# A change to a kernel

A Trainium2 kernel in Tile. Each change is traced through the code before it is run; then its result is given, and at the end why.

## The inputs

From the reference program:

~~~python
D_MODEL = 1024
BATCH = 1
SEQ = 256
DEPTH = 2
DEC_BATCH = 1
DEC_SEQ = 512
PAST_LEN = 128
N_HEADS = 8
N_KV_HEADS = 2
HEAD_DIM = 128
GROUP = N_HEADS // N_KV_HEADS
ATTN_W = N_HEADS * HEAD_DIM
KV_W = N_KV_HEADS * HEAD_DIM
Q_BLOCK = 128
ROPE_THETA = 10000.0
ROPE_AXIS_DIM = HEAD_DIM // 2
GRID_W = 64
D_CONV = 1024
CONV_K = 31
N_BRANCH = 2
D_FF = -(-8 * D_MODEL // (3 * 256)) * 256
EPS = 1e-6
D_IN = ATTN_W + 2 * KV_W + 2 * D_CONV + N_BRANCH * D_MODEL
kernel_name = "hybrid_conv_axial_gqa_encoder"
_drawn_inputs = setup_inputs
def setup_inputs(seed: int = 0) -> dict:
    key = jax.random.key(seed)
    ks = jax.random.split(key, 20)
    f32 = jnp.float32
    def nrm(k, shape, scale):
        return jax.random.normal(k, shape, f32) * scale
    def gain(k, shape):
        return 1.0 + 0.02 * jax.random.normal(k, shape, f32)
    return {
        "x_prompt": nrm(ks[0], (BATCH, SEQ, D_MODEL), 1.0),
        "x_sample": nrm(ks[1], (DEC_BATCH, DEC_SEQ, D_MODEL), 1.0),
        "g_mix": gain(ks[2], (DEPTH, D_MODEL)),
        "w_in": nrm(ks[3], (DEPTH, D_MODEL, D_IN), D_MODEL ** -0.5),
        "g_q": gain(ks[4], (DEPTH, HEAD_DIM)),
        "g_k": gain(ks[5], (DEPTH, HEAD_DIM)),
        "w_dw": nrm(ks[6], (DEPTH, CONV_K, D_CONV), CONV_K ** -0.5),
        "b_dw": nrm(ks[7], (DEPTH, D_CONV), 0.02),
        "ln_g": gain(ks[8], (DEPTH, D_CONV)),
        "ln_b": nrm(ks[9], (DEPTH, D_CONV), 0.02),
        "w_pw": nrm(ks[10], (DEPTH, D_CONV, D_MODEL), D_CONV ** -0.5),
        "b_gate": nrm(ks[11], (DEPTH, N_BRANCH * D_MODEL), 0.02),
        "w_out": nrm(ks[12], (DEPTH, D_MODEL, D_MODEL), D_MODEL ** -0.5),
        "g_ffn": gain(ks[13], (DEPTH, D_MODEL)),
        "w_gu": nrm(ks[14], (DEPTH, D_MODEL, 2 * D_FF), D_MODEL ** -0.5),
        "w_down": nrm(ks[15], (DEPTH, D_FF, D_MODEL), D_FF ** -0.5),
        "g_final": gain(ks[16], (D_MODEL,)),
    }
def setup_inputs(seed=0):
    import zlib
    import numpy as np
    out = dict(_drawn_inputs(seed))
    spreads = {}
    factors = {'g_mix': 4.723,
     'g_q': 8.0,
     'g_k': 8.0,
     'b_dw': 2.964,
     'ln_g': 4.964,
     'ln_b': 5.701,
     'b_gate': 8.0,
     'g_ffn': 2.757,
     'g_final': 2.861}
    for name, (base, spread) in spreads.items():
        noise = np.random.default_rng([zlib.crc32(name.encode()), seed]).standard_normal(out[name].shape)
        drawn = base * np.exp(spread * noise) if base else spread * noise
        out[name] = __import__('jax').numpy.asarray(drawn.astype(out[name].dtype))
    for name, factor in factors.items():
        out[name] = (out[name] * factor).astype(out[name].dtype)
    return out
~~~

## The kernel

This version passes the check below. Parts that the changes do not touch are left out, as marked.

~~~python
import heapq
from collections import deque
from contextlib import ExitStack
import numpy as np
import concourse.bacc as bacc
import concourse.bass as bass
import concourse.tile as tile
from concourse import mybir
from concourse.bass_utils import run_bass_kernel_spmd
from concourse.masks import make_identity
F32 = mybir.dt.float32
F32R = mybir.dt.float32r
# ... lines 13 to 16 left out
P = 128
D = 1024
KC = D // P
NP, NS = 256, 512
T = NP + NS
NT = T // P
L = 2
H, KV, HD = 8, 2, 128
GROUP = H // KV
CK = 31
PAD = CK // 2
DFF = 2816
NFF = DFF // P
EPS = 1e-6
GRID_W = 64
# ... lines 32 to 37 stand in the diff
V_GMIX, V_GFFN, V_GFIN, V_BDW, V_LNG, V_LNB, V_BGATE, V_WDW = 0, 8, 16, 24, 32, 40, 48, 64
VEC = V_WDW + CK * KC
W_QB, W_KB, W_VB = 0, H * HD, H * HD + KV * HD
W_U = W_VB + KV * HD
class Clock:
    def __init__(self):
        self.now = 0.0
        self.heap = []
        self.seq = 0
        self.dve = 0.0
        self.chains = [deque() for _ in range(3)]
        self.turn = 0
        self.waiting = deque()
        self.pump = lambda: None
    def at(self, dt, fn):
        heapq.heappush(self.heap, (self.now + dt, self.seq, fn))
        self.seq += 1
    def later(self, dt, fn):
        once = Once(fn)
        self.at(dt, once)
# ... lines 58 to 64 left out
    def tap(self):
        for c in self.chains[:2]:
            if not c and self.waiting:
                c.extend(self.waiting.popleft())
# ... lines 69 to 78 left out
    def force(self, y):
        while (y.normed is None or y.normed.fn is not None) and (self.heap or self.left()):
            if not self.tap():
                t, _, fn = heapq.heappop(self.heap)
                self.now = max(self.now, t)
                fn()
    def drain(self):
        while self.heap or self.left():
            while self.heap:
                t, _, fn = heapq.heappop(self.heap)
# ... lines 89 to 94 left out
class Vector:
    def __init__(self, engine, clock):
        self.engine, self.clock = engine, clock
# ... lines 98 to 106 left out
class Once:
    def __init__(self, fn):
        self.fn = fn
# ... lines 110 to 115 left out
class Ready:
    def need(self, p):
        pass
def trunk(tc, x_in, x_tok, w_a, w_qkv, w_pw, w_out, w_gu, w_down, vecs, gqk, rope, y_out):
    nc = tc.nc
    clock = Clock()
    vector = Vector(nc.vector, clock)
    with ExitStack() as ctx:
        cst = ctx.enter_context(tc.tile_pool(name="cst", bufs=1))
        wpool = ctx.enter_context(tc.tile_pool(name="wpool", bufs=1))
# ... lines 126 to 133 left out
            return upool.tile([P, CONV_N], dtype, name=name, tag="U", bufs=N_U)
        def U(name, dtype=F32):
            return UC(name, dtype)[:, :T]
        def Z(name, n=ZP):
            return wpool.tile([P, n], F32, name=name, tag="z", bufs=N_Z)
        def HT(name, dtype=F32, n=512):
            return upool.tile([P, n], dtype, name=name, tag="H", bufs=N_H)
        def XP(name, shape=(P, D), dtype=F32):
            return wpool.tile(list(shape), dtype, name=name, tag="xp", bufs=N_XP)
        def X(name, j):
            return XP(name)[:, :T] if j < N_XP else U(name)
        def PS(name):
            return psum.tile([P, 512], F32, name=name, tag="s", bufs=8)
        def S(name, n):
            return spool.tile([P, n], F32, name=name, tag="small", bufs=24)
        def vcol(l, base, j):
            return vec[:, l * VEC + base + j: l * VEC + base + j + 1]
        def mm(out, lhsT, rhs, start, stop, us=None):
            nc.tensor.matmul(out, lhsT, rhs, start=start, stop=stop)
            clock.now += us or out.shape[-1] / 2400.0
        def turn(out, in_):
            nc.tensor.transpose(out, in_, ident)
            clock.now += 0.109
        def act(out, in_, func=AF.Copy, **kw):
            nc.scalar.activation(out, in_, func, **kw)
        def sub_lo(engine, lo, x, hi):
            engine.tensor_tensor(lo, x, hi.bitcast(F32), op=ALU.subtract)
# ... lines 161 to 209 stand in the diff
                return w.out
# ... lines 211 to 217 stand in the diff
            def __getitem__(self, i):
                return weights.get(self.srcs[i])
            def free(self, *idx):
                for i in idx or range(len(self.srcs)):
                    weights.free(self.srcs[i])
        class Stream:
            def __init__(self):
# ... lines 225 to 233 stand in the diff
                        return False
                    self.ws = self.blocks[self.n][0]
                    self.gen = self.blocks[self.n][1](self.ws)
                    self.n += 1
                start = clock.now
                try:
                    next(self.gen)
                except StopIteration:
                    self.gen = None
                    self.ws.free()
                self.work += clock.now - start
                clock.tick()
                return True
            def run(self, end, stop=None):
                while self.work < end:
                    if stop is not None and self.done(stop):
                        return
                    if not self.step():
                        return
            def done(self, key):
                i = self.index[key]
                return self.n > i + 1 or (self.n == i + 1 and self.gen is None)
            def until(self, key):
                while not self.done(key):
                    self.step()
        weights = Weights()
        stream = Stream()
        clock.pump = weights.pump
        PASSES = ((0, 0), (0, 1), (1, 0))
        class Wide:
            def __init__(self, name):
                self.name, self.t = name, {}
            def cols(self, k, b, s):
                n = SPLITS[s][1]
                if s not in self.t:
                    self.t[s] = [wpool.tile([P, KC * n], F32R, name=f"{self.name}{v}{s}", tag=f"Q{s}", bufs=2)
                                 for v in "hl"]
                return self.t[s][b][:, k * n:(k + 1) * n]
            def cut(self, k, b, i):
                s, e = (0, i) if i < 2 else (1, i - 2)
# ... lines 274 to 283 stand in the diff
                for p, (a, b) in enumerate(PASSES):
                    mm(ps[:, :n], w[a][:, k * P:(k + 1) * P], hT.cols(k, b, s),
                       k == 0 and p == 0, k == KC - 1 and p == 2)
                if k % per == per - 1 and k < KC - 1:
                    yield
            yield
            return ps
        def proj_two(ws, hT, s, names):
            t0, n = SPLITS[s]
            ps = [PS(name) for name in names]
            for k in range(KC):
                for w, o in zip(ws, ps):
                    for p, (a, b) in enumerate(PASSES):
                        mm(o[:, :n], w[a][:, k * P:(k + 1) * P], hT.cols(k, b, s),
                           k == 0 and p == 0, k == KC - 1 and p == 2)
                if k % 2 and k < KC - 1:
                    yield
            yield
            return ps
        def proj_b(ws, hT, i, name):
            ps = PS(name)
            for k in range(KC):
                wk = slice((k % 4) * 256, (k % 4 + 1) * 256)
                for p, (a, b) in enumerate(PASSES):
                    mm(ps[:, :256], hT.cut(k, b, i), ws[k // 4][a][:, wk],
                       k == 0 and p == 0, k == KC - 1 and p == 2)
                if k == 3:
                    yield
# ... lines 312 to 320 stand in the diff
                t0, n = self.parts[p]
                sl = slice(t0, t0 + n)
                if j == 0:
                    act(self.ss[:, sl], self.x[j][:, sl], AF.Square)
                else:
                    sq = HT(f"{self.name}sq{j}_{p}")[:, :n]
                    if pool:
                        nc.gpsimd.tensor_tensor(sq, self.x[j][:, sl], self.x[j][:, sl], op=ALU.mult)
                    else:
                        act(sq, self.x[j][:, sl], AF.Square)
                    for f in self.jobs[p]:
                        f()
                    engine = nc.gpsimd if p and j in ADD_POOL else vector
                    self.jobs[p].append(Once(lambda: engine.tensor_tensor(
                        self.ss[:, sl], self.ss[:, sl], sq, op=ALU.add)))
                if j == KC - 1:
                    clock.at(N_ACC, self.jobs[p][-1])
                    self.finish(p)
            def finish(self, p):
                t0, n = self.parts[p]
                m = n // P
                vs, rb = S(f"{self.name}vs{p}", m), HT(f"{self.name}rb{p}")[:, :n]
                rstd = []
                def var():
                    ps = PS(f"{self.name}var{p}")
                    for i in range(m):
                        mm(ps[:, 2 * i:2 * i + 2], self.ss[:, t0 + i * P:t0 + (i + 1) * P], ones[:, 0:2], True, True, 0.1)
                    vector.tensor_copy(vs, ps[:, :2 * m].rearrange("p (i c) -> p i c", c=2)[:, :, 0])
                    rsqrt(vs, vs, 1.0, EPS)
                def spread():
                    vector.tensor_copy(rb.rearrange("p (i c) -> p i c", c=P),
                                       vs.rearrange("p (i c) -> p i c", c=1).broadcast_to([P, m, P]))
                def flip():
# ... lines 354 to 377 stand in the diff
                if getattr(y, which) is None:
                    setattr(y, which, Wide(name))
                h = getattr(y, which)
                act(h.cols(j, 0, p), t)
                return lambda: sub_lo(nc.gpsimd if j % 4 in LO_POOL[p] else vector, h.cols(j, 1, p), t, h.cols(j, 0, p))
            return out
        def layer_blocks(l):
# ... lines 385 to 391 stand in the diff
            y.nm = nm
            def tables():
                y.tabs = []
                gqk_sb = HT(nm("gqk"))
                rope_sb = XP(nm("rope"), (P, 2, 512))
                nc.sync.dma_start(gqk_sb, gqk)
                nc.sync.dma_start(rope_sb, rope.rearrange("a p c -> p a c"))
                clock.at(3.0, lambda: table_products(gqk_sb, rope_sb))
            def table_products(gqk_sb, rope_sb):
                for w in range(2):
# ... lines 402 to 406 left out
                    nc.gpsimd.tensor_tensor(tab[:, 0], cosb, gb, op=ALU.mult)
                    for a in range(2):
                        for f in range(2):
                            d0, s0 = a * 64 + f * 32, a * 64 + (1 - f) * 32
                            gs = g[:, s0:s0 + 32].rearrange("p (o c) -> p o c", o=1).broadcast_to([P, 4, 32])
                            nc.gpsimd.tensor_tensor(tab[:, 1, :, d0:d0 + 32], sinb[:, :, d0:d0 + 32], gs, op=ALU.mult)
                    y.tabs.append(tab)
            y.tables = tables
            def rope_body(w, name, done):
                def body(ws):
# ... lines 417 to 421 left out
                    def rotate(i, ps):
                        pos = i if i < 2 else i - 2
                        tt = HT(f"{name}t{i}")
                        raw, t2 = tt[:, 0:256], tt[:, 256:512]
# ... lines 426 to 450 left out
                    def flip(h):
                        def f():
                            for job in pre:
                                job()
                            hi, lo = outs[h] = (U(f"{name}Thi{h}", F32R), U(f"{name}Tlo{h}", F32R))
                            tps, sls = [], [slice(b * 384, (b + 1) * 384) for b in range(2)]
                            for b in range(2):
                                tps.append(PS(f"{name}T{h}_{b}")[:, :384])
                                for i in range(3):
                                    turn(tps[b][:, i * P:(i + 1) * P],
                                         holders[b][:, i * 256 + h * HD:i * 256 + (h + 1) * HD])
                            for b in range(2):
                                act(hi[:, sls[b]], tps[b])
                            for b in range(2):
                                sub_lo(vector, lo[:, sls[b]], tps[b], hi[:, sls[b]])
# ... lines 466 to 482 left out
            def set_q(g):
                def done(outs, rr, f):
                    y.q[g], y.srq[g] = (outs, f), rr
                return done
            def v_body(ws):
                y.v = [(U(nm(f"vhi{h}"), F32R), U(nm(f"vlo{h}"), F32R)) for h in range(KV)]
                for i in range(NT):
                    y.norm.need(0 if i < 2 else 1)
                    ps = yield from proj_b(ws, y.hT, i, nm(f"v{i}"))
                    sl = slice(i * P, (i + 1) * P)
# ... lines 493 to 496 left out
            def conv(j, z):
# ... lines 498 to 502 left out
                    def f():
                        vector.scalar_tensor_tensor(y.y[j], z[:, k:k + CONV_N], wcol(k), y.y[j],
                                                    op0=ALU.mult, op1=ALU.add)
# ... lines 506 to 510 left out
                def add():
                    if y.ysum is None:
                        y.ysum = XP(nm("ysum"))[:, :CONV_N]
                        nc.gpsimd.tensor_copy(y.ysum, y.y[j])
                    else:
                        nc.gpsimd.tensor_tensor(y.ysum, y.ysum, y.y[j], op=ALU.add)
                    y.convs += 1
                    if y.convs == KC:
                        clock.at(LN_AFTER, lambda: channel_norm(y))
                taps = [tap(k) for k in range(1, CK - 1)] + [last]
                clock.waiting.append([first] + taps)
            def ag_half(j, ws, w0, s, part):
# ... lines 523 to 533 left out
                if l in TWO_AG and (j, s) == (0, 0):
                    pg, pa = yield from proj_two([ws[w0], ws[w0 + 1]], y.hT, s, [nm(f"ug{j}_{s}"), nm(f"ua{j}_{s}")])
                    act(sg[:, t0:t0 + n], pg[:, :n])
                else:
                    pg = yield from proj_a(ws[w0], y.hT, s, nm(f"ug{j}_{s}"))
# ... lines 539 to 553 left out
            def ag_body(*js):
                def body(ws):
                    parts = [{} for _ in js]
# ... lines 557 to 562 left out
            def gl_body(idx):
                def body(ws):
# ... lines 565 to 567 left out
                    for s, (t0, n) in enumerate(SPLITS):
                        pg = yield from proj_a(ws[0], y.hT, s, nm(f"gl{idx}_{s}"))
# ... lines 570 to 580 left out
            for b in FILL:
                kind, _, n = b.partition(":")
# ... lines 583 to 590 left out
                else:
                    g = {"k": 0, "v": 1, "q": 2 + n}[kind]
                    body = {"k": lambda: rope_body(1, nm("k"), set_k), "v": lambda: v_body,
                            "q": lambda: rope_body(0, nm(f"q{n}"), set_q(n))}[kind]()
                    stream.add([key], nm(f"wqkv{g}"), [w_qkv[l, g, k] for k in range(2)], body)
            def pw_gate(j, mj, gj, pcs, t0, n):
                sl = slice(t0, t0 + n)
                def gate():
# ... lines 599 to 604 left out
                    hi, lo = y.mT[-1]
# ... lines 606 to 608 left out
            def pw_body(*js):
                def body(ws):
# ... lines 611 to 615 left out
                    pcs, parts = {}, {}
                    for s in range(2):
                        if s == 0 and len(js) > 1:
                            two = yield from proj_two([ws[e] for e in range(2)], y.zT, s, [nm(f"c{j}_{s}") for j in js])
                            pcs.update({(j, s): ps for j, ps in zip(js, two)})
                            continue
                        for e, j in enumerate(js):
# ... lines 623 to 625 left out
                            if s == (0 if apart else 1):
                                parts[j] = U(nm(f"mj{j}")), U(nm(f"gj{j}"))
                                nc.sync.dma_start(parts[j][1], g_dram[l][j])
                                nc.sync.dma_start(parts[j][0], m_dram[l][j])
                            pcs[j, s] = yield from proj_a(ws[e], y.zT, s, nm(f"c{j}_{s}"))
                            if s == 1:
                                ws.free(e)
                            if apart:
                                pw_gate(j, *parts[j], [(s, pcs.pop((j, s)))], *SPLITS[s])
                            elif s == 1:
                                pw_gate(j, *parts[j], [(r, pcs.pop((j, r))) for r in range(2)], 0, T)
# ... lines 637 to 642 stand in the diff
                        for f in y.gates:
                            f()
# ... lines 645 to 655 stand in the diff
                            if s == 1:
                                ws.free(e)
# ... lines 658 to 694 stand in the diff
                def body(ws):
                    parts = LAST if last and l == L - 1 else SPLITS
                    norm = None
                    if last and l < L - 1:
                        nxt = layers[l + 1]
                        norm = nxt.norm = Norm(nxt.nm("n1"), y.xs, lambda j: vcol(l + 1, V_GMIX, j), parts,
                                               split_into(nxt, "hT", nxt.nm("h1")))
                    elif last:
                        norm = Norm("nf", y.xs, lambda j: vcol(l, V_GFIN, j), parts, give, place=True)
                    end = len(parts) - 1
                    chunks = range(2 * len(cs))
                    order = [(chunks, j, p) for j in range(KC) for p in range(len(parts))]
                    if last:
                        order = [(es, j, p) for p in range(len(parts))
                                 for es in ((chunks,) if p and l == L - 1 else (chunks[:2], chunks[2:])) for j in range(KC)]
                    for es, j, p in order:
                        t0, n = parts[p]
                        ps = PS(nm(f"d{cs[0] + es[0]}_{j}_{p}"))
                        for e in es:
                            for q, (a, b) in enumerate(PASSES):
                                mm(ps[:, :n], ws[e][a][:, j * P:(j + 1) * P], y.acts[cs[0] + e][b][:, t0:t0 + n],
                                   e == es[0] and q == 0, e == es[-1] and q == 2)
                        yield
                        xs = y.xs[j][:, t0:t0 + n]
                        vector.tensor_tensor(xs, ps[:, :n], xs, op=ALU.add)
                        if p == end and j == KC - 1:
                            ws.free(*es)
                        if not last or es[-1] != chunks[-1]:
                            continue
                        norm.add(j, p)
                        if l < L - 1 and p == end:
                            nc.sync.dma_start(x_dram[j], y.xs[j])
                    for c in cs:
                        y.acts.pop(c), y.acts.pop(c + 1)
                return body
            def give(j, p, t):
                t0, n = LAST[p]
# ... lines 732 to 739 stand in the diff
            add_gu(0, 1)
            for c in range(2, NFF, 2):
                add_gu(c)
                if c < NFF - 2:
                    add_down(c - 2)
                add_gu(c + 1)
            add_down(NFF - 4, NFF - 2)
            return y
        def sigmoids(y):
            for i, (_, f) in enumerate(y.sig):
                f(SIG_FIRST + SIG_EACH * i)
            y.sig.clear()
        def flush(y):
            if len(y.sig) >= SIG_MAX or (any(ag for ag, _ in y.sig) and clock.left() < SIG_LEFT):
                sigmoids(y)
        def attention(y):
            l, nm = y.l, y.nm
            probs, pairs, jobs, outs = {}, {}, {}, []
# ... lines 758 to 788 left out
            def flip(n):
# ... lines 790 to 793 left out
                hi, lo = pairs[n // 2]
# ... lines 795 to 806 left out
            def values(m):
# ... lines 808 to 811 left out
                hi, lo = pairs.pop(m)
# ... lines 813 to 826 left out
                def out():
                    vector.tensor_tensor(mh, av[:, :256], y.sga[h][:, ts], op=ALU.mult)
                    nc.sync.dma_start(m_dram[l][h][:, ts], mh)
                    if t == 4:
                        y.m_done += 1
# ... lines 832 to 863 left out
        YO = (0, ZOFF[1] - PAD)
# ... lines 865 to 881 left out
                def add():
                    if j:
                        a, b = sqs[0][:, :CONV_N], sqs.pop()[:, :CONV_N]
                        vector.tensor_tensor(a, a, b, op=ALU.add)
                    if j == KC - 1:
                        clock.at(VAR_AFTER, variance)
                def f():
                    for s, (t0, n) in enumerate(SPLITS):
                        sl = slice(YO[s], YO[s] + n)
                        vector.tensor_tensor(ys[j][:, sl], ys[j][:, sl], mean[s][:, :n], op=ALU.subtract)
                    clock.at(0.5, square)
# ... lines 893 to 914 left out
            def scale(j):
                def f():
                    for s, (t0, n) in enumerate(SPLITS):
                        sl = slice(YO[s], YO[s] + n)
                        vector.tensor_tensor(ys[j][:, sl], ys[j][:, sl], rstd[s][:, :n], op=ALU.mult)
                    if j in SILU_AT:
                        clock.at(0.5, lambda: silus(j))
                return f
# ... lines 923 to 931 left out
        def split_z(y):
            def part(j, s):
                n = SPLITS[s][1]
                src = y.y[j][:, YO[s]:YO[s] + n]
                hi, lo = y.zT.cols(j, 0, s), y.zT.cols(j, 1, s)
                act(hi, src)
                sub_lo(nc.gpsimd if j % 2 else vector, lo, src, hi)
# ... lines 939 to 969 left out
        y.norm, y.hT = Ready(), Wide("L0_h1")
# ... lines 971 to 977 left out
        def turned(ps, s, j, tiles):
            t0, n = SPLITS[s]
# ... lines 980 to 991 left out
        weights.next = 1e9
# ... lines 993 to 995 left out
        banks = {j: PS(f"xT0_{j}") for j in range(0, KC, 2)}
# ... lines 997 to 999 left out
        for j, ps in banks.items():
# ... lines 1001 to 1013 left out
        stream.step()
        stream.step()
        for j in range(KC):
            ps = PS(f"xT1_{j}")
            turned(ps, 1, j, range(4))
            taken(ps, 1, j)
            if j == 3:
                stream.step()
        weights.next = 0.0
        for y in layers:
            clock.at(TABLES_AT if y.l else 1.0, y.tables)
            for b in FILL[:BEFORE]:
                stream.until((y.l, b))
                flush(y)
            attention(y)
            stream.until((y.l, f"down:{NFF - 2}"))
        clock.drain()
FILL = ["ag2", "k", "q:0", "gl:0", "ag:4", "ag:2", "ag:3", "gl:8", "v", "gl:9", "gl:1", "q:1", "ag:5", "ag:6",
        "gl:10", "gl:2", "q:2", "ag:7", "gl:3", "gl:14", "gl:12", "gl:4", "gl:11", "q:3", "gl:5", "gl:13", "gl:7",
# ... lines 1033 to 1039 stand in the diff
FILL_US = 6.3
LATE_US = 3.7
PW_MAX = 10
PW_START = 3.0
ZS_AT = 2.3
ZS_STEP = 0.6
# ... lines 1046 to 1051 left out
W_STEP = 2.9
# ... lines 1053 to 1063 left out
ADD_POOL = (1, 3, 5)
N_ACC = 0.8
N_STEPS = ((1.2, 1.0), (2.8, 0.8), (3.4, 1.0), (3.5, 1.2))
N_EACH = (0.5, 0.8)
N_Z = 3
N_H = 6
N_U = 24
N_WS = 4
N_WH = 8
N_XP = 6
def _rope_tables():
    half = HD // 4
# ... lines 1076 to 1114 left out
        "w_gu": _tile_a(i["w_gu"]),
# ... lines 1116 to 1131 left out
~~~

## The check

Each version is built for the chip and then run in the instruction-level simulator with its race detector on. The run must end, and the outputs must be finite and agree with the reference within bounds. A version can fail by a data race, a semaphore race, a deadlock, NaN or inf, wrong values, a read of memory that it has not written, or a refusal by the build. The simulator fills memory that was never written with NaN and refuses most reads of bytes that still belong to an earlier tile. Tile gives a tile its slot at its first write; tiles of one tag take their slots in the order in which the code first writes them, while other ready work may be reordered; a deadlock over slots is found when the kernel is built. The race detector takes semaphore waits and drains, with what follows from them, as order. Queue order serves between TensorE's matmuls and transposes, except in the row-tile case below; on another engine it does not order a compute instruction's write after an earlier compute instruction's read, whatever the distance. It also counts as data races, when nothing orders them, two engines on one PSUM bank and 32-partition quadrant, reads included; two matmuls from different row tiles of one tiling mode into one bank and quadrant; and two Pool instructions in which different Q7 cores both read or both write the same 16 partitions, the cores being counted from each operand's start partition. A wait on an engine's compute instruction covers its earlier compute instructions. Most reads of SBUF or PSUM bytes last written under another tensor's name are refused, padding included.

## Change 1, to the kernel above

~~~diff
--- before.py
+++ after.py
@@ -32,6 +32,9 @@
 THETA = 10000.0
 SPLITS = ((0, NP), (NP, NS))
 LAST = ((0, 512), (512, 256))
+HN = T // 2
+HALVES = ((0, HN), (HN, HN))
+KH = KC // 2
 ZP = PAD + NP + PAD + NS + PAD
 ZOFF = (PAD, PAD + NP + PAD)
 CONV_N = ZP - 2 * PAD
@@ -161,49 +164,103 @@
         def rsqrt(out, in_, scale, eps):
             nc.gpsimd.tensor_scalar(in_, in_, scale, eps, op0=ALU.mult, op1=ALU.add)
             nc.gpsimd.tensor_tensor(out, in_, nhalf[:, :in_.shape[-1]], op=ALU.pow)
-        class Source:
+        class Stage:
             def __init__(self, name, src):
-                self.name, self.src, self.stage, self.out, self.live = name, src, None, None, False
+                self.name, self.src, self.tile = name, src, None
             def load(self):
-                self.stage = wpool.tile([P, 1024], F32, name="st_" + self.name, tag="ws", bufs=N_WS)
-                nc.sync.dma_start(self.stage, self.src)
-            def split(self, engines):
+                self.tile = wpool.tile([P, 1024], F32, name="st_" + self.name, tag="ws", bufs=N_WS)
+                nc.sync.dma_start(self.tile, self.src)
+        class Unit:
+            size, step, last = 2, 2, 1
+            def __init__(self, name, stages):
+                self.name, self.stages, self.out, self.live = name, stages, None, False
+            def make(self, engines):
                 hi = wpool.tile([P, 1024], F32R, name="hi_" + self.name, tag="wh", bufs=N_WH)
                 lo = wpool.tile([P, 1024], F32R, name="lo_" + self.name, tag="wh", bufs=N_WH)
-                act(hi, self.stage)
+                stage = self.stages[0].tile
+                act(hi, stage)
                 n = 1024 // len(engines)
                 for i, e in enumerate(engines):
                     sl = slice(i * n, (i + 1) * n)
-                    sub_lo(e, lo[:, sl], self.stage[:, sl], hi[:, sl])
+                    sub_lo(e, lo[:, sl], stage[:, sl], hi[:, sl])
                 self.out = (hi, lo)
+        class Quarter(Unit):
+            size, step = 1, 1
+            def __init__(self, name, quad, m, last):
+                super().__init__(f"{name}m{m}", quad.stages)
+                self.quad, self.m, self.last = quad, m, last
+            def make(self, engines):
+                src = self.quad.operand(self.m)
+                both = wpool.tile([P, 1024], F32R, name="wq_" + self.name, tag="wh", bufs=N_WH)
+                hi, lo = both[:, :512], both[:, 512:]
+                act(hi, src)
+                sub_lo(engines[0], lo, src, hi)
+                self.out = (hi, lo)
+        class Quad:
+            def __init__(self, name, stages, cut):
+                self.name, self.stages, self.cut, self.sums = name, stages, cut, {}
+            def total(self, i):
+                if i not in self.sums:
+                    b = lambda r, c: self.cut(self.stages, r, c)
+                    x, z = {1: lambda: (b(1, 2), b(1, 1)), 2: lambda: (b(2, 2), self.total(1)),
+                            3: lambda: (b(2, 2), b(1, 2)), 4: lambda: (b(2, 1), self.total(2))}[i]()
+                    t = HT(f"T{i}_{self.name}")
+                    vector.tensor_tensor(t, x, z, op=ALU.subtract)
+                    self.sums[i] = t
+                return self.sums[i]
+            def operand(self, m):
+                return {1: lambda: self.cut(self.stages, 1, 1), 2: lambda: self.cut(self.stages, 2, 1),
+                        3: lambda: self.cut(self.stages, 2, 2), 4: lambda: self.total(4), 5: lambda: self.total(1),
+                        6: lambda: self.total(2), 7: lambda: self.total(3)}[m]()
         class Weights:
             def __init__(self):
-                self.all, self.loaded, self.ready, self.live, self.next = [], 0, 0, 0, 0.0
+                self.all, self.stages = [], []
+                self.loaded, self.staged, self.ready, self.live, self.next = 0, 0, 0, 0, 0.0
             def add(self, name, srcs):
-                new = [Source(f"{name}_{i}", src) for i, src in enumerate(srcs)]
+                new = []
+                for i, src in enumerate(srcs):
+                    stage = Stage(f"{name}_{i}", src)
+                    self.stages.append(stage)
+                    new.append(Unit(f"{name}_{i}", [stage]))
+                self.all.extend(new)
+                return new
+            def add_quads(self, name, pairs, cut, order):
+                quads = []
+                for i, srcs in enumerate(pairs):
+                    stages = [Stage(f"{name}_{2 * i + j}", src) for j, src in enumerate(srcs)]
+                    self.stages.extend(stages)
+                    quads.append(Quad(f"{name}_{i}", stages, cut))
+                new = [Quarter(f"{name}_{e}", quads[e], m, 2 * (e not in [q for _, q in order[n + 1:]]))
+                       for n, (m, e) in enumerate(order)]
                 self.all.extend(new)
                 return new
             def load(self):
-                if self.loaded < len(self.all) and self.loaded - self.ready < N_WS:
-                    self.all[self.loaded].load()
+                if self.loaded < len(self.stages) and self.staged < N_WS:
+                    self.stages[self.loaded].load()
                     self.loaded += 1
+                    self.staged += 1
                     return True
                 return False
+            def here(self, w):
+                return all(stage.tile is not None for stage in w.stages)
             def split(self, engines=(nc.gpsimd,)):
-                while self.loaded <= self.ready:
-                    self.load()
                 w = self.all[self.ready]
-                assert self.live < N_WH // 2
-                self.live += 1
+                while not self.here(w):
+                    assert self.load()
+                assert self.live + w.size <= N_WH
+                self.live += w.size
                 w.live = True
-                w.split(engines)
+                w.make(engines)
+                self.staged -= w.last
                 self.ready += 1
-                self.next = max(self.next, clock.now + W_STEP)
+                self.next = max(self.next, clock.now + W_STEP * w.step / 2)
             def pump(self):
                 while self.load():
                     pass
-                if self.ready < self.loaded and clock.now >= self.next and self.live < N_WH // 2:
-                    self.split()
+                if self.ready < len(self.all) and clock.now >= self.next:
+                    w = self.all[self.ready]
+                    if self.here(w) and self.live + w.size <= N_WH:
+                        self.split()
             def get(self, w):
                 while w.out is None:
                     self.split()
@@ -211,7 +268,7 @@
             def free(self, w):
                 if w.live:
                     w.live = False
-                    self.live -= 1
+                    self.live -= w.size
         class Handle:
             def __init__(self, srcs):
                 self.srcs = srcs
@@ -225,9 +282,11 @@
                 self.blocks, self.index = [], {}
                 self.n, self.gen, self.ws, self.work = 0, None, None, 0.0
             def add(self, keys, name, srcs, body):
+                self.put(keys, weights.add(name, srcs), body)
+            def put(self, keys, units, body):
                 for key in keys:
                     self.index[key] = len(self.blocks)
-                self.blocks.append((Handle(weights.add(name, srcs)), body))
+                self.blocks.append((Handle(units), body))
             def step(self):
                 if self.gen is None:
                     if self.n >= len(self.blocks):
@@ -274,10 +333,46 @@
                 return self.cols(k, b, s)[:, e * P:(e + 1) * P]
         class Chunks(list):
             def cols(self, k, b, s):
-                t0, n = SPLITS[s]
+                t0, n = HALVES[s]
                 return self[k][b][:, t0:t0 + n]
-        def proj_a(w, hT, s, name):
-            t0, n = SPLITS[s]
+        class Seven:
+            ROOM = (("Q1", KC * 512), ("Q1", KC * 512), ("Q0", KC * 256), ("Q0", KC * 256))
+            def __init__(self, name):
+                self.name, self.piece, self.free, self.n = name, {}, [], 0
+            def cols(self, m, k, b):
+                if (m, k, b) not in self.piece:
+                    if not self.free:
+                        if self.n < len(self.ROOM):
+                            tag, n = self.ROOM[self.n]
+                            t = wpool.tile([P, n], F32R, name=f"{self.name}_{self.n}", tag=tag, bufs=2)
+                        else:
+                            t, n = U(f"{self.name}_{self.n}", F32R), T
+                        self.n += 1
+                        self.free = [t[:, i * HN:(i + 1) * HN] for i in range(n // HN)]
+                    self.piece[m, k, b] = self.free.pop(0)
+                return self.piece[m, k, b]
+        def seven(ws, order, h, ready, name, done):
+            banks = {}
+            for n, (m, e) in enumerate(order):
+                ready(m)
+                w = ws[n]
+                at = {2: 1, 3: 5}.get(m, m)
+                if at == m:
+                    banks[e, m] = PS(f"{name}{e}m{m}")
+                ps = banks[e, at][:, :HN]
+                for k in range(KH):
+                    for p, (a, b) in enumerate(PASSES):
+                        nc.tensor.matmul(ps, w[a][:, k * P:(k + 1) * P], h.cols(m, k, b),
+                                         start=at == m and k == 0 and p == 0, stop=k == KH - 1 and p == 2,
+                                         skip_group_check=at != m)
+                        clock.now += HN / 2400.0
+                    if k == 1:
+                        yield
+                ws.free(n)
+                done(m, e, banks)
+                yield
+        def proj_a(w, hT, s, name, parts=SPLITS):
+            t0, n = parts[s]
             ps = PS(name)
             per = 4 if s == 0 else 2
             for k in range(KC):
@@ -312,9 +407,12 @@
             yield
             return ps
         class Norm:
-            def __init__(self, name, x, gain, parts, out, place=False):
+            def __init__(self, name, x, gain, parts, out, place=False, to=None, order=None, more=None):
                 self.name, self.x, self.gain, self.parts, self.out = name, x, gain, parts, out
-                self.place = place
+                self.place, self.to = place, to
+                self.order = order or [range(KC)] * len(parts)
+                self.more = more or [[] for _ in parts]
+                self.marks = {}
                 self.ss = U(name + "ss")
                 self.jobs = [[] for _ in parts]
             def add(self, j, p, pool=False):
@@ -354,24 +452,30 @@
                     rstd.append(PS(f"{self.name}R{p}"))
                     for i in range(m):
                         turn(rstd[0][:, i * P:(i + 1) * P], rb[:, i * P:(i + 1) * P])
-                def scale(j):
+                def scale(i):
                     def f():
-                        if j < KC:
-                            t = self.x[j][:, t0:t0 + n] if self.place else HT(f"{self.name}t{j}_{p}")[:, :n]
+                        if i < KC:
+                            j = self.order[p][i]
+                            t = (self.to(j, p) if self.to else self.x[j][:, t0:t0 + n] if self.place
+                                 else HT(f"{self.name}t{j}_{p}")[:, :n])
                             vector.scalar_tensor_tensor(t, self.x[j][:, t0:t0 + n], self.gain(j), rstd[0][:, :n],
                                                         op0=ALU.mult, op1=ALU.mult)
                             last.append(self.out(j, p, t))
-                        if j:
-                            last[j - 1]()
+                        if i:
+                            last[i - 1]()
                     return f
                 last = []
                 e = n / 512.0
                 steps = list(zip(N_STEPS, (var, spread, flip)))
                 steps += [((N_STEPS[3][0] + N_EACH[0] * j, N_STEPS[3][1] + N_EACH[1] * j), scale(j)) for j in range(KC + 1)]
+                for i, f in enumerate(self.more[p]):
+                    j = KC + 1 + i
+                    steps.append(((N_STEPS[3][0] + N_EACH[0] * j, N_STEPS[3][1] + N_EACH[1] * j), f))
                 for dt, f in steps:
                     self.jobs[p].append(clock.later(dt[0] + dt[1] * e, f))
-            def need(self, p):
-                for f in self.jobs[p]:
+            def need(self, p, more=None):
+                jobs = self.jobs[p]
+                for f in jobs if more is None else jobs[:len(jobs) - len(self.more[p]) + more]:
                     f()
         def split_into(y, which, name):
             def out(j, p, t):
@@ -385,7 +489,7 @@
             y = Layer()
             y.l, y.hT, y.norm, y.gated = l, None, None, set()
             y.q, y.srq, y.sga, y.y, y.ysum, y.sig, y.convs = {}, {}, {}, {}, None, [], 0
-            y.mT, y.xs, y.h2, y.norm2, y.acts, y.silu = Chunks(), [], None, None, {}, {}
+            y.mT, y.xs, y.h2, y.norm2, y.acts, y.silu, y.up = Chunks(), [], None, None, {}, {}, {}
             y.z_live, y.h_free, y.m_done, y.silus, y.split = 0, 0, 0, 0, 0
             y.gates, y.zs, y.zT, y.normed = [], [], Wide(f"L{l}_zs"), None
             nm = lambda s: f"L{l}_{s}"
@@ -637,6 +741,42 @@
                 return body
             for js in ((0, 1),) + tuple((j,) for j in range(2, KC)):
                 stream.add([(l, f"pw:{j}") for j in js], nm(f"wpw{js[0]}"), [w_pw[l, j] for j in js], pw_body(*js))
+            def ffn_norm():
+                y.h2 = Seven(nm("h2"))
+                raw, tot = {}, {}
+                def to(j, p):
+                    k, half = j % KH, j // KH
+                    if (k, p) not in raw:
+                        raw[k, p] = U(nm(f"hr{k}_{p}"))
+                    return raw[k, p][:, half * HN:(half + 1) * HN]
+                def cut(m, k, t, engine):
+                    hi, lo = y.h2.cols(m, k, 0), y.h2.cols(m, k, 1)
+                    act(hi, t)
+                    return lambda: sub_lo(engine, lo, t, hi)
+                def out(j, p, t):
+                    k = j % KH
+                    if p == 0:
+                        return cut(1 if j < KH else 2, k, t, nc.gpsimd if j % 2 else vector)
+                    if j >= KH:
+                        return cut(4, k, t, nc.gpsimd)
+                    if k % 2 == 0:
+                        tot[k] = tot[k + 1] = U(nm(f"hs{k}"))
+                    s = part(k)
+                    vector.tensor_tensor(s, t, to(k + KH, 1), op=ALU.add)
+                    return cut(5, k, s, vector if k == 3 else nc.gpsimd)
+                def part(k):
+                    return tot[k][:, (k % 2) * HN:(k % 2 + 1) * HN]
+                def more(m, k):
+                    def f():
+                        a11, a12, a21, s = to(k, 0), to(k + KH, 0), to(k, 1), part(k)
+                        d, x, z = {6: (s, s, a11), 7: (a21, a11, a21), 3: (a12, a12, s)}[m]
+                        vector.tensor_tensor(d, x, z, op=ALU.subtract)
+                        low = cut(m, k, d, vector if k % 2 else nc.gpsimd)
+                        clock.at(0.3, low) if not k % 2 else low()
+                    return f
+                return Norm(nm("n2"), y.xs, lambda j: vcol(l, V_GFFN, j), HALVES, out, to=to,
+                            order=[range(KC), [*range(KH, KC), *range(KH)]],
+                            more=[[], [more(m, k) for m in (6, 7, 3) for k in range(KH)]])
             def out_body(*js):
                 def body(ws):
                     if js[0] == 0:
@@ -645,11 +785,10 @@
                         for j in range(KC):
                             y.xs.append(X(nm(f"x{j}"), j))
                             nc.sync.dma_start(y.xs[j], x_in[j] if l == 0 else x_dram[j])
-                        y.norm2 = Norm(nm("n2"), y.xs, lambda j: vcol(l, V_GFFN, j), SPLITS,
-                                       split_into(y, "h2", nm("h2")))
-                    for s, (t0, n) in enumerate(SPLITS):
+                        y.norm2 = ffn_norm()
+                    for s, (t0, n) in enumerate(HALVES):
                         for e, j in enumerate(js):
-                            ps = yield from proj_a(ws[e], y.mT, s, nm(f"o{j}_{s}"))
+                            ps = yield from proj_a(ws[e], y.mT, s, nm(f"o{j}_{s}"), HALVES)
                             xs = y.xs[j][:, t0:t0 + n]
                             vector.tensor_tensor(xs, ps[:, :n], xs, op=ALU.add)
                             y.norm2.add(j, s)
@@ -658,37 +797,59 @@
                 return body
             for js in tuple((j,) for j in range(KC - 2)) + ((KC - 2, KC - 1),):
                 stream.add([(l, f"out:{j}") for j in js], nm(f"wo{js[0]}"), [w_out[l, j] for j in js], out_body(*js))
-            def gu_half(c, ws, w0, s):
-                if s == 0:
-                    y.silu[c] = U(nm(f"silu{c}"))
-                t = y.silu[c]
-                t0, n = SPLITS[s]
-                sl = slice(t0, t0 + n)
-                y.norm2.need(s)
-                if c == 0 and s in TWO_GU:
-                    pg, pu = yield from proj_two([ws[w0], ws[w0 + 1]], y.h2, s, [nm(f"fg{c}_{s}"), nm(f"fu{c}_{s}")])
-                    act(t[:, sl], pg[:, :n], AF.Silu)
-                    if s == 1:
-                        ws.free(w0)
-                else:
-                    pg = yield from proj_a(ws[w0], y.h2, s, nm(f"fg{c}_{s}"))
-                    act(t[:, sl], pg[:, :n], AF.Silu)
-                    if s == 1:
-                        ws.free(w0)
-                    pu = yield from proj_a(ws[w0 + 1], y.h2, s, nm(f"fu{c}_{s}"))
-                vector.tensor_tensor(t[:, sl], pu[:, :n], t[:, sl], op=ALU.mult)
-                if s == 1:
-                    ws.free(w0 + 1)
+            def gu_cut(stages, r, c):
+                return stages[c - 1].tile[:, (r - 1) * 512:r * 512]
+            def gu_body(order, *cs):
+                tmp = {}
+                def ready(m):
+                    if m in (1, 2):
+                        y.norm2.need(0)
+                    else:
+                        y.norm2.need(1, {4: 0, 5: 0, 6: KH, 7: 2 * KH, 3: 3 * KH}[m])
+                def done(m, e, banks):
+                    c = cs[e]
+                    bank = lambda i: banks[e, i][:, :HN]
+                    first, second = slice(0, HN), slice(HN, T)
+                    if m == 1:
+                        z = Z(nm(f"fz{c}"))
+                        tmp[e] = z[:, :HN], z[:, HN:T]
+                        act(tmp[e][0], bank(1))
+                    elif m == 2:
+                        if c not in y.silu:
+                            y.silu[c] = U(nm(f"silu{c}"))
+                        act(y.silu[c][:, first], bank(1), AF.Silu)
+                    elif m == 6:
+                        m1, u2 = tmp[e]
+                        vector.tensor_tensor(u2, bank(6), m1, op=ALU.add)
+                    elif m == 7:
+                        if c not in y.silu:
+                            y.silu[c] = U(nm(f"silu{c}"))
+                        g = y.silu[c]
+                        up = y.up[c] = Z(nm(f"fu{c}"))[:, :T]
+                        u3, u2 = tmp[e]
+                        vector.tensor_tensor(u3, bank(7), u2, op=ALU.add)
+                        vector.tensor_tensor(up[:, second], bank(5), u3, op=ALU.add)
+                        vector.tensor_tensor(g[:, second], bank(4), u3, op=ALU.add)
+                        def half():
+                            act(g[:, second], g[:, second], AF.Silu)
+                            clock.at(0.6, lambda: vector.tensor_tensor(
+                                g[:, second], g[:, second], up[:, second], op=ALU.mult))
+                        clock.at(1.6, half)
+                    elif m == 3:
+                        finish(c, e, bank)
+                def finish(c, e, bank):
+                    first = slice(0, HN)
+                    g, up = y.silu.pop(c), y.up.pop(c)
                     hi, lo = U(nm(f"acthi{c}"), F32R), U(nm(f"actlo{c}"), F32R)
-                    act(hi, t)
-                    sub_lo(vector, lo, t, hi)
+                    vector.tensor_tensor(up[:, first], bank(5), tmp[e][1], op=ALU.add)
+                    vector.tensor_tensor(g[:, first], g[:, first], up[:, first], op=ALU.mult)
                     y.acts[c] = (hi, lo)
-                    y.silu.pop(c)
-            def gu_body(*cs):
+                    def parts():
+                        act(hi, g)
+                        clock.at(1.0, lambda: sub_lo(vector, lo, g, hi))
+                    clock.at(1.5, parts)
                 def body(ws):
-                    for s in range(2):
-                        for e, c in enumerate(cs):
-                            yield from gu_half(c, ws, 2 * e, s)
+                    yield from seven(ws, order, y.h2, ready, nm(f"f{cs[0]}"), done)
                 return body
             def down_body(*cs):
                 last = cs[-1] == NFF - 2
@@ -732,8 +893,12 @@
                 nc.sync.dma_start(y_out[j, :, t0:t0 + n], t)
                 return lambda: None
             def add_gu(*cs):
-                stream.add([(l, f"gu:{c}") for c in cs], nm(f"wgu{cs[0]}"),
-                           [w_gu[l, b + c] for c in cs for b in (0, NFF)], gu_body(*cs))
+                order = [(m, e) for m in (1, 4, 5, 6, 7, 2, 3) for e in range(1)]
+                if len(cs) > 1:
+                    order = [(m, e) for m in (1, 2, 4, 5, 6, 7, 3) for e in range(len(cs))]
+                units = weights.add_quads(nm(f"wgu{cs[0]}"), [[w_gu[l, b + c] for b in (0, NFF)] for c in cs],
+                                          gu_cut, order)
+                stream.put([(l, f"gu:{c}") for c in cs], units, gu_body(order, *cs))
             def add_down(*cs):
                 stream.add([(l, f"down:{c}") for c in cs], nm(f"wd{cs[0]}"), [w_down[l, c + e] for c in cs for e in range(2)],
                            down_body(*cs))
@@ -1033,7 +1198,6 @@
         "gl:15", "gl:6"]
 SILU_AT = (5, 7)
 TWO_AG = (1,)
-TWO_GU = (1,)
 BEFORE = 7
 SIG_MAX = 3
 SIG_LEFT = 25
~~~

### Trace

1. Hunks in order.
   - Constants HN=384, HALVES and KH=4.
   - `Source` becomes `Stage` (tag "ws"), `Unit` (two "wh" slots), `Quarter` (one "wh" slot) and `Quad` (sums in tag "H"). `Weights` counts `staged` and `size`.
   - `Stream.put` is added. `Chunks.cols` uses HALVES.
   - `Seven` takes pieces from Q1, Q1, Q0, Q0 and then U. `seven` issues seven products per weight pair.
   - `proj_a` takes `parts`. `Norm` gains `to`, `order`, `more` and a partial `need`.
   - `ffn_norm` writes U tiles hr and hs and the pieces. `out_body` runs in halves.
   - `gu_body` recombines the banks through z, silu, up and act tiles. `add_gu` builds the order. TWO_GU is removed.

2. Algebra. Is any product paired wrongly? Let A11=to(k,0), A12=to(k+4,0), A21=to(k,1), A22=to(k+4,1).
   - Totals: T1=B12-B11, T2=B22-T1, T3=B22-B12, T4=B21-T2.
   - Activations: S1=A21+A22 (m 5), S2=S1-A11 (m 6), S3=A11-A21 (m 7), S4=A12-S2 (m 3).
   - `done` gives gate first = M1+M2, U2=M6+M1, U3=M7+U2, up second=M5+U3, gate second=M4+U3 and up first=M5+M3+U2.
   - With T4=B21-T2 the plus on M4 is right. The algebra closes.

3. PSUM. M2 adds into M1's bank and M3 into M5's bank, with `start=at == m and ...` false. M1 and M5 opened those same columns with start, so their bits are set, and the Trainium skill's PSUM page says a matmul without the flag then accumulates. `up[:, second]` reads bank 5 at m 7, before the m 3 code, so it takes M5 alone. This closes.

4. U slots (24). Seven needs 7*4*2=56 pieces. The room holds 10+10+5+5=30, so 26 pieces go to 13 U tiles.
   - In p 0 of the norm: mT 16, x 2, ss 1, hr 4, which is 23.
   - At m 7: x 2, hr 8, hs 2, silu 2, pieces 9, which is 23.
   - At m 3: hr of p 1 is finished, so 2+4+2+2+13=23.
   - At gu 21: 2+13, acts of 18 to 20 (6), silu 1, new hi and lo 2, which is 24.
   
   These fit.

5. Deferred work in `gu_body`. Can `act(hi, g)` be coded before the product of the second half? `half` is due 1.6 after m 7. For a lone chunk, m 2 and m 3 follow, 1.92 each. With two chunks, m 3 follows at least 1.92 later, and its `parts` is due 1.5 after that. The steps are short enough that the multiply comes first. The last down works chunks[:2] for eight steps of 0.64 (5.1), in the last layer of 1.28 (10.2), before touching chunk 21, whose lo arrives about 3.2 after (3.8 in the last layer). This closes.

6. Deferred low parts in `more`: `clock.at(0.3, low) if not k % 2 else low()`. For even k the lo piece is written by a heap entry that `need` does not force. Is it coded before the matmul that reads `h.cols(m, k, 1)`? For k=2 the `if k == 1: yield` gives a tick after 0.96, longer than 0.3, so k=2 closes. For k=0 no tick stands between `ready(m)` and the read, because PASSES' second entry (0,1) reads lo at once. So k=0's f must have run at least 0.3 before the last tick ahead of `ready(m)`.

7. Times for p=1, from `finish(1)` at t=0 with e=0.75. Step j is due at 3.5+0.5j+(1.2+0.8j)*0.75 = 4.4+1.1j. The extra jobs start at j=9. So m 6 is due at 14.3, 15.4, 16.5, 17.6; m 7 at 18.7, 19.8, 20.9, 22.0; m 3 at 23.1, 24.2, 25.3, 26.4.

8. Clock in the first block. Each (m, e) is 4*3*384/2400=1.92, with ticks every 0.96. The order for two chunks is m 1, 2, 4, 5, 6, 7, 3, each twice. `var` adds 3*0.1 and `flip` 3*0.109, together 0.627, both within the early steps of this block. `finish(1)` is called in the resumption that ends the last out block, so no matmul time stands between it and this block. The printed code here adds no other clock time.
   - `ready(6)` at 8*1.92+0.63=15.99. Ticks at 15.03 (k=0 runs, low due 15.33) and 15.99 (low runs). Closes.
   - `ready(7)` at 19.83. Ticks at 18.87 (k=0 runs, low due 19.17) and 19.83 (low runs). Closes, by 0.17.
   - `ready(3)` at 23.67. The tick at 22.71 is before 23.1, so k=0 runs only at the tick at 23.67. Its low is then due at 23.97.

9. What follows at m 3? `need(1, 12)` finds k=0's job spent; it runs k=1 to 3 and never touches the heap entry. The next instructions are the matmuls of m 3, chunk 0, k=0: (0,0) reads hi, which `act(hi, t)` wrote, and (0,1) reads lo, which nothing has written yet in code order. Forcing k=0 inside `need` would not have helped, since its low would still be deferred. The first tick that can run the low comes after k=1.

10. What memory is that lo? Pieces 0 to 31 go to m 1, 2, 4 and 5. Piece 30 opens the first U tile, and from there each two-piece U tile holds hi and lo of one (m, k). So (3, 0) is a fresh U tile whose first half hi writes and whose second half is unwritten under its name, its slot having belonged to an earlier U tile. Tile orders the later sub as a write after the read; it cannot make the matmul wait for a write coded after it. The read meets stale or unwritten bytes. The tick body is among the left-out lines; the count assumes it runs entries whose time has come.

11. Remaining places. `need(1, 0)` for m 4 and 5 forces every scale job including j=8, and `last[i - 1]()` writes each low, so those are whole. Weight counts: a Quarter takes one "wh" slot and a Unit two, against N_WH=8; the staging release `w.last` is 2 at a quad's final product. The new subtractions on Pool touch SBUF only.

12. Weighing. The algebra, banks and slots hold. The fault met first is the m 3, k=0 low part, deferred by 0.3 past the matmul that reads it in each layer's first gate/up block. It is fixed by code order, so every schedule has it. The forecast is a refused read of bytes not written under that tile's name. The doubt is the unprinted tick and any clock advance of about 0.4 or more in the block, which could bring the low forward.

Verdict before the run: it reads memory that it has not written, or goes out of bounds (chance of passing: 27 in 100).

### Result

The version deadlocked.

~~~text
DeadlockException: Deadlock detected!
Tile st_L0_wgu3_0_6839 (needed by I-6840, InstDMACopy from kernel.py::172) is waiting for a slot of tag 'ws' of pool 'wpool' (bufs=4); all of that tag's slots are held by st_L0_wd0_0_6650, st_L0_wd0_1_6652, st_L0_wgu2_0_6622, st_L0_wgu2_1_6624.
Tile L0_fu1_6754 (needed by I-6756, InstTensorTensor from kernel.py::108) is waiting for a slot of tag 'z' of pool 'wpool' (bufs=3); all of that tag's slots are held by L0_fu0_6734, L0_fz0_6467, L0_fz1_6492.
If the tiles on a line above must be live at the same time, raise bufs= for their tag or give some of them another tag.
  line 1291, in kernel: with tile.TileContext(nc) as tc, tc.manual_schedule():
~~~

## Trying a fix

The z line of the message names the cycle. `order` for chunks 0 and 1 runs both m 7 products before either m 3. `fz0` and `fz1` are kept by `tmp`, because `finish` reads u2 at m 3, and `fu0` is kept for the same `finish`; the three fill `bufs=3`. The write of `fu1` at m 7 of chunk 1 precedes both finishes, so no slot can come free. The ws line, with `wgu3` behind `wd0` and `wgu2`, is a queue behind that stop. The change's `Z(nm(f"fu{c}"))` set it off. The repair must need at most three z tiles. After m 7, u3 is dead once both second halves are formed, and u2 dies at `finish`, so the up halves can overwrite them. This needs no SBUF space and keeps the product order. Separately, steps 6 to 9 found an unforced low part in `more`; it is now written at once.

~~~diff
--- before.py
+++ after.py
@@ -490,5 +490,5 @@
             y.l, y.hT, y.norm, y.gated = l, None, None, set()
             y.q, y.srq, y.sga, y.y, y.ysum, y.sig, y.convs = {}, {}, {}, {}, None, [], 0
-            y.mT, y.xs, y.h2, y.norm2, y.acts, y.silu, y.up = Chunks(), [], None, None, {}, {}, {}
+            y.mT, y.xs, y.h2, y.norm2, y.acts, y.silu = Chunks(), [], None, None, {}, {}
             y.z_live, y.h_free, y.m_done, y.silus, y.split = 0, 0, 0, 0, 0
             y.gates, y.zs, y.zT, y.normed = [], [], Wide(f"L{l}_zs"), None
@@ -772,6 +772,5 @@
                         d, x, z = {6: (s, s, a11), 7: (a21, a11, a21), 3: (a12, a12, s)}[m]
                         vector.tensor_tensor(d, x, z, op=ALU.subtract)
-                        low = cut(m, k, d, vector if k % 2 else nc.gpsimd)
-                        clock.at(0.3, low) if not k % 2 else low()
+                        cut(m, k, d, vector if k % 2 else nc.gpsimd)()
                     return f
                 return Norm(nm("n2"), y.xs, lambda j: vcol(l, V_GFFN, j), HALVES, out, to=to,
@@ -826,13 +825,12 @@
                             y.silu[c] = U(nm(f"silu{c}"))
                         g = y.silu[c]
-                        up = y.up[c] = Z(nm(f"fu{c}"))[:, :T]
                         u3, u2 = tmp[e]
                         vector.tensor_tensor(u3, bank(7), u2, op=ALU.add)
-                        vector.tensor_tensor(up[:, second], bank(5), u3, op=ALU.add)
                         vector.tensor_tensor(g[:, second], bank(4), u3, op=ALU.add)
+                        vector.tensor_tensor(u3, bank(5), u3, op=ALU.add)
                         def half():
                             act(g[:, second], g[:, second], AF.Silu)
                             clock.at(0.6, lambda: vector.tensor_tensor(
-                                g[:, second], g[:, second], up[:, second], op=ALU.mult))
+                                g[:, second], g[:, second], u3, op=ALU.mult))
                         clock.at(1.6, half)
                     elif m == 3:
@@ -840,8 +838,8 @@
                 def finish(c, e, bank):
                     first = slice(0, HN)
-                    g, up = y.silu.pop(c), y.up.pop(c)
+                    g, up = y.silu.pop(c), tmp[e][1]
                     hi, lo = U(nm(f"acthi{c}"), F32R), U(nm(f"actlo{c}"), F32R)
-                    vector.tensor_tensor(up[:, first], bank(5), tmp[e][1], op=ALU.add)
-                    vector.tensor_tensor(g[:, first], g[:, first], up[:, first], op=ALU.mult)
+                    vector.tensor_tensor(up, bank(5), up, op=ALU.add)
+                    vector.tensor_tensor(g[:, first], g[:, first], up, op=ALU.mult)
                     y.acts[c] = (hi, lo)
                     def parts():
~~~

A pair of chunks now holds two z tiles and a lone chunk one, within three. The gate's second half is formed before u3 is overwritten, and the deferred multiply reads the new value there. Every low part of `more` is coded before the matmul that `need` guards. No tile or space is added. The remaining risk is a later slot cycle in U, H or ws that this stop hid, since U is counted at 24 of 24. Chance of passing: 73 in 100.

The patched version passed the check.

The run confirms that the build now orders every instruction and that the values agree; the patched version was not run on a chip. The patch cures the slot fault for the check. It gives up the 0.3 delay of the even-k low parts, and the up product must now wait for the gate's addition. No run tested the low-part hunk or the `z` hunks alone. The cause calls the ws line "a queue behind that stop"; the message prints only its holders, so that reading is likely, not shown.

## Why change 1 failed

The rule that decides the case: a tile gets its slot at its first write, tiles of one tag are first written in code order, and under `tc.manual_schedule()` each engine issues its instructions in the order in which the code writes them. A release that the code places behind such a write helps only if it can be ordered ahead of it. Here the message shows all three `z` slots still held when nothing more could be ordered, and the `finish` reads that would end `fz0`, `fz1` and `fu0` are all coded behind the write of `fu1`.

Before the change the gate/up code took no `z` tile. `gu_half` multiplied the up bank straight into the silu tile, so the tag was out of play there.

On a chip. The build stops while the instructions are being ordered, so no program exists and nothing reaches a chip.

The trace in hindsight. No step counted tag `z`. Step 4 tallied only U, and step 11 went over weights and staging but not this tag, so step 12's "banks and slots hold" rested on an unmade count. Step 2 had the fact needed: U2 feeds M5+M3+U2, which puts the last read of each fz after both chunks' m 7. Lone-chunk blocks of the failing version need only two slots, so only each layer's two-chunk first block shows the fault.

Steps 6 to 10 found that the low part of (3, 0) can be coded after its reader. That stays not run, since the build stopped first, so step 12's "The fault met first" and its forecast of a refused read were wrong; the timing of that low part also rests on a 0.627 sum and on ticks whose body is not printed. The patched version no longer has that hazard. Step 12's "every schedule has it" holds only if that count does: the clock runs while the code is written, so it alone sets the order of the two.

To carry over. When a block is reordered so that several chunks interleave, count for every tag the change touches the tiles live at each first write, from the last read backwards, against its `bufs`. Here two chunks of two long-lived `z` tiles met three slots.
